# A change to a kernel

A Trainium2 kernel in raw Bass. Each change is traced through the code before it is run; then its result is given, and at the end why.

## The inputs

From the reference program:

~~~python
D_MODEL = 1024
BATCH = 1
SEQ = 2048
DEPTH = 1
MEM_LEN = 256
GLA_HEADS = 4
GLA_DK = D_MODEL // 16
GLA_DV = D_MODEL // 8
GLA_KW = GLA_HEADS * GLA_DK
GLA_WIDTH = GLA_HEADS * GLA_DV
GLA_GATE_RANK = 16
GLA_TAU = 16.0
GLA_CHUNK = 64
CONV_CH = D_MODEL // 4
CONV_WIDTH = 3
XA_HEADS = 4
XA_DH = D_MODEL // 16
XA_WIDTH = XA_HEADS * XA_DH
MIX_WIDTH = GLA_WIDTH + CONV_CH + XA_WIDTH
IN_SIZES = (GLA_KW, GLA_KW, GLA_WIDTH, GLA_WIDTH, GLA_GATE_RANK,
            CONV_CH, CONV_CH, CONV_CH, XA_WIDTH)
IN_COLS = sum(IN_SIZES)
D_FF = 4 * D_MODEL
LN_EPS = 1e-5
RMS_EPS = 1e-6
kernel_name = "hybrid_gla_shortconv_memxattn_deepnorm"
_drawn_inputs = setup_inputs
def setup_inputs(seed: int = 0) -> dict:
    key = jax.random.key(seed)
    ks = jax.random.split(key, 20)
    f32 = jnp.float32
    beta = (8.0 * DEPTH) ** -0.25
    def nrm(k, shape, scale):
        return jax.random.normal(k, shape, f32) * scale
    L = DEPTH
    return {
        "x": jax.random.normal(ks[0], (BATCH, SEQ, D_MODEL), f32),
        "mem": jax.random.normal(ks[1], (BATCH, MEM_LEN, D_MODEL), f32),
        "w_in": nrm(ks[2], (L, D_MODEL, IN_COLS), D_MODEL ** -0.5),
        "w_gate_up": nrm(ks[3], (L, GLA_GATE_RANK, GLA_KW), GLA_GATE_RANK ** -0.5),
        "b_gate": nrm(ks[4], (L, GLA_KW), 0.1),
        "conv_w": nrm(ks[5], (L, CONV_WIDTH, CONV_CH), CONV_WIDTH ** -0.5),
        "gla_norm_g": 1.0 + nrm(ks[6], (L, GLA_DV), 0.02),
        "w_mem_kv": nrm(ks[7], (L, D_MODEL, 2 * XA_WIDTH), D_MODEL ** -0.5),
        "w_out": nrm(ks[8], (L, MIX_WIDTH, D_MODEL), beta * MIX_WIDTH ** -0.5),
        "ln1_g": 1.0 + nrm(ks[9], (L, D_MODEL), 0.02),
        "ln1_b": nrm(ks[10], (L, D_MODEL), 0.02),
        "w_ff1": nrm(ks[11], (L, D_MODEL, D_FF), D_MODEL ** -0.5),
        "w_ff2": nrm(ks[12], (L, D_FF, D_MODEL), beta * D_FF ** -0.5),
        "ln2_g": 1.0 + nrm(ks[13], (L, D_MODEL), 0.02),
        "ln2_b": nrm(ks[14], (L, D_MODEL), 0.02),
    }
def setup_inputs(seed=0):
    import zlib
    import numpy as np
    out = dict(_drawn_inputs(seed))
    spreads = {}
    factors = {'b_gate': 6.1,
     'gla_norm_g': 22.899,
     'ln1_g': 2.734,
     'ln1_b': 2.766,
     'ln2_g': 7.522,
     'ln2_b': 7.883,
     'mem': 3.957,
     'w_mem_kv': 3.886}
    for name, (base, spread) in spreads.items():
        noise = np.random.default_rng([zlib.crc32(name.encode()), seed]).standard_normal(out[name].shape)
        drawn = base * np.exp(spread * noise) if base else spread * noise
        out[name] = __import__('jax').numpy.asarray(drawn.astype(out[name].dtype))
    for name, factor in factors.items():
        out[name] = (out[name] * factor).astype(out[name].dtype)
    return out
~~~

## The kernel

This version passes the check below. Parts that the changes do not touch are left out, as marked.

~~~python
from contextlib import ExitStack
import concourse.bass as bass
from concourse import mybir
F32 = mybir.dt.float32
F32R = mybir.dt.float32r
U8 = mybir.dt.uint8
ALU = mybir.AluOpType
ACT = mybir.ActivationFunctionType
AX_X = mybir.AxisListType.X
P = 128
BLK = 512
CH = 128
NCH = BLK // CH
LEVELS = [1, 2, 4, 8, 16, 32, 64]
DK, DV, HEADS = 64, 128, 4
RANK = 16
LN_EPS, RMS_EPS = 1e-5, 1e-6
ALPHA = 2.0 ** 0.25
TAU = 16.0
RAW = 2
RING = 4
J_OUT_A, J_XQ, J_Q, J_OUT_B, J_K, J_C0, J_H0, J_V = 0, 4, 6, 8, 12, 14, 15, 16
# ... lines 23 to 29 stand in the diff
K_ORDER = [3, 0, 2, 1]
K_READY = [2, 5, 6, 8]
ROWS_USED_B = 34
Y_TILE = [6, 7, 4, 0, 1, 5, 2, 3]
class Shared:
    pass
def three_products(pe):
    def three(dst, a_hi, a_lo, b_hi, b_lo, first, last, onto=False):
        pe.matmul(dst, a_hi, b_lo, start=first, stop=False, skip_group_check=onto)
        pe.matmul(dst, a_lo, b_hi, start=False, stop=False, skip_group_check=onto)
        return pe.matmul(dst, a_hi, b_hi, start=False, stop=last, skip_group_check=onto)
    return three
def hybrid_layer(nc, x, mem, w_in, w_gate_up, b_gate, conv_w, gla_norm_g, w_mem_kv, w_out,
                 ln1_g, ln1_b, w_ff1, w_ff2, ln2_g, ln2_b, normed, out):
    S, D = x.shape[1], x.shape[2]
    KT = D // P
    NBLK = S // BLK
    DFF = w_ff1.shape[2]
    M = mem.shape[1]
    HALF = S // 2
    NT = HALF // P
    assert (KT, NBLK, M, DFF) == (8, 4, 256, 4096)
    x_rows = x[0]
    out_rows = out[0]
    win_v = w_in[0].rearrange("(k p) n -> p k n", p=P)
    wout_v = w_out[0].rearrange("(k p) n -> p k n", p=P)
    wkv_v = w_mem_kv[0].rearrange("(k p) n -> p k n", p=P)
    w1_v = w_ff1[0].rearrange("(k p) n -> p k n", p=P)
    w2_rows = w_ff2[0]
    COL_Q, COL_V, COL_G = 0, 512, 1024
    COL_LOW = 1536
# ... lines 61 to 72 left out
    with ExitStack() as ctx:
        def sb(name, shape, dt=F32):
            return ctx.enter_context(nc.sbuf_tensor(name, shape, dt))
        def sem(name):
            return ctx.enter_context(nc.semaphore(name))
# ... lines 78 to 96 left out
        with ExitStack() as expand:
            def expand_sb(name, shape, dt=F32):
                return expand.enter_context(nc.sbuf_tensor(name, shape, dt))
# ... lines 100 to 109 left out
            with ExitStack() as late:
                ff.x_hi = late.enter_context(nc.sbuf_tensor("x_hi", [P, 4, 7, 512], F32R))
                ff.x_lo = late.enter_context(nc.sbuf_tensor("x_lo", [P, 4, 7, 512], F32R))
            with ExitStack() as early:
                early.enter_context(nc.sbuf_tensor("x_hi_first", [P, 3, 7, 512], F32R))
                x_ops2 = early.enter_context(nc.sbuf_tensor("x_ops2", [P, 1792], F32))
                early.enter_context(nc.sbuf_tensor("x_hi_rest", [P, 1792], F32))
                early.enter_context(nc.sbuf_tensor("x_lo_first", [P, 3, 7, 512], F32R))
                early.enter_context(nc.sbuf_tensor("x_lo_part", [P, 1560], F32))
                x_piece2 = early.enter_context(nc.sbuf_tensor("x_piece2", [P, 1024], F32))
            ff.w_raw = [raw[:, 0, :], raw[:, 1, :], w_b12[:, :], w_b22[:, :]]
            ff.x_piece_of = [x_piece, x_piece2]
            ff.x_ops_of = [ff.x_ops, x_ops2]
        with ExitStack() as contract:
            def contract_sb(name, shape, dt=F32):
                return contract.enter_context(nc.sbuf_tensor(name, shape, dt))
            contract_sb("expand_part", [P, 12288 + 3072])
            ff.acc = [contract_sb("acc0", [P, NT, D]), contract_sb("acc1", [P, NT, D])]
            ff.g1_row = contract_sb("g1_row", [P, D])
            ff.b1_row = contract_sb("b1_row", [P, D])
            ff.g2_row = contract_sb("g2_row", [P, D])
            ff.b2_row = contract_sb("b2_row", [P, D])
        rows = sb("rows", [P, 4, D])
        y_hi = sb("y_hi", [P, KT, BLK], F32R)
        y_lo = sb("y_lo", [P, KT, BLK], F32R)
        xT_hi = sb("xT_hi", [P, KT, BLK], F32R)
        xT_lo = sb("xT_lo", [P, KT, BLK], F32R)
        qT = sb("qT", [P, 2, BLK])
        kT = sb("kT", [P, 2, BLK])
        v_rows = sb("v_rows", [P, NCH, HEADS * DV])
        xqT = sb("xqT", [P, 2, BLK])
        u = sb("u", [P, 2, BLK + 2])
        gate = sb("gate", [P, 2, BLK])
        k_dec = sb("k_dec", [P, BLK])
        b_last = sb("b_last", [P, 2, NCH])
        decay_last = sb("decay_last", [P, 2, NCH])
        k_lev = sb("k_lev", [P, 5, BLK])
# ... lines 147 to 153 stand in the diff
        y_raw = sb("y_raw", [P, 2, BLK])
        xy_raw = sb("xy_raw", [P, 2, BLK])
        xp = sb("xp", [P, 4, M])
        xpT = sb("xpT", [P, 2, 4 * P])
        k_dec_rows = xp[:, 0:2, :].rearrange("p a (b n) -> p (a b) n", n=P)
        probs = xpT[:, 0, 0:2 * CH]
        mkT = sb("mkT", [P, 2, M])
        mv = sb("mv", [P, 2, 256])
        masks = sb("masks", [P, 6, 2 * 64], U8)
        low = sb("low", [P, KT, 2 * RANK], F32R)
        w_gate = sb("w_gate", [2 * RANK, 256])
        xmax, xnmax, xsum, xrec = (few[:, 4 * i:4 * i + 4] for i in range(4))
        taps = few[:, 16:22].rearrange("p (c w) -> p c w", c=2)
        gate_bias = few[:, 22:24]
        rms_g = few[:, 26:27]
        eps_rms = few[:, 27:28]
        lowT = y_raw[0:2 * RANK, 1, :]
        low_raw = gin[:, 0, 0:KT * RANK].rearrange("p (k n) -> p k n", k=KT)
        mask_f = gin[:, 1, 0:384].rearrange("p (l n) -> p l n", l=6)
        main_banks = ctx.enter_context(nc.psum_tensor("main", [P, RING, 512], F32))
# ... lines 174 to 181 stand in the diff
        main_free = [sem(f"main_free{i}") for i in range(RING)]
        sc_done = [sem(f"sc_done{i}") for i in range(2)]
        sc_free = [sem(f"sc_free{i}") for i in range(2)]
        ob_done, ob_free = sem("ob_done"), sem("ob_free")
        aux_done, aux_free = sem("aux_done"), sem("aux_free")
        x_landed = [sem(f"x_landed{i}") for i in range(4)]
        res_landed = [sem(f"res_landed{i}") for i in range(4)]
        stored = [sem(f"stored{i}") for i in range(4)]
        mem_landed = [sem(f"mem_landed{i}") for i in range(2)]
        small_landed, const_done, const_step = sem("small_landed"), sem("const_done"), sem("const_step")
        xt_hi_done = sem("xt_hi_done")
        low_hi_done, low_split = sem("low_hi_done"), sem("low_split")
        ln_stats, ln_rstd, ln_out = sem("ln_stats"), sem("ln_rstd"), sem("ln_out")
        soft_ready = sem("soft_ready")
        expo_ready, exp_ready, prep_ready = sem("expo_ready"), sem("exp_ready"), sem("prep_ready")
        sq_ready, rms_ready, on_ready = sem("sq_ready"), sem("rms_ready"), sem("on_ready")
        gin_ready, yraw_ready, yhi_ready, y_ready = sem("gin_ready"), sem("yraw_ready"), sem("yhi_ready"), sem("y_ready")
        xmax_ready, xp_ready = sem("xmax_ready"), sem("xp_ready")
        act_step, dve_step = sem("act_step"), sem("dve_step")
        ff.banks, ff.main_banks, ff.sc_banks = [sc[0], sc[1], ob, aux], main_banks, sc_banks
        ff.main, ff.xg_banks = main, [[sc[0], sc[1]], [ob, aux]]
        ff.col_landed = sem("col_landed")
        ff.x_piece_landed = [sem(f"x_piece_landed{i}") for i in range(2)]
        ff.xg_done, ff.x_evac, ff.x_sum = sem("xg_done"), sem("x_evac"), sem("x_sum")
        ff.x_hi_done, ff.x_lo_done = sem("x_hi_done"), sem("x_lo_done")
        ff.w1_landed = [sem(f"w1_landed{i}") for i in range(4)]
        ff.w_sum, ff.slot_used = sem("w_sum"), sem("slot_used")
        ff.sem, ff.raw, ff.w_hi, ff.w_lo, ff.ident, ff.eps_ln = sem, raw, w_hi, w_lo, ident, eps_ln
        ff.hi_done, ff.lo_done, ff.row_used = hi_done, lo_done, row_used
        ff.main_free, ff.main_done, ff.stored = main_free, main_done, stored
        ff.first_slot = 28 * NBLK + 4
# ... lines 213 to 215 left out
        block = ctx.enter_context(nc.Block())
        def mixer_blocks_over(eng):
# ... lines 218 to 221 left out
            eng.wait_ge(aux_done, AUX_USES * NBLK)
# ... lines 223 to 376 left out
        def _(pe):
# ... lines 378 to 399 left out
            def row_piece(t, j0, i, c, a_hi, a_lo, kt0):
# ... lines 401 to 407 left out
                tok = slice(P * c, P * c + P)
                for k in range(2):
                    ins = three(main[c][:, :], a_hi[:, kt0 + k, tok], a_lo[:, kt0 + k, tok], hi[:, k, :],
# ... lines 411 to 419 left out
            def aux_turn(t, use):
                pe.wait_ge(aux_free, AUX_USES * t + use)
            def transpose_k(t, hp):
                pe.wait_ge(prep_ready, 2 * t + hp + 1)
                aux_turn(t, AUX_GLA + AUX_PAIR * hp)
                for c in range(NCH):
                    ins = pe.transpose(aux[:, P * c:P * c + P], k_dec[:, CH * c:CH * c + CH], ident[:, :])
                ins.then_inc(aux_done, 1)
            def score(t, hp, c):
                tok = slice(CH * c, CH * c + CH)
                if c == 0:
                    pe.wait_ge(prep_ready, 2 * t + hp + 1)
                for e in range(2):
                    pe.wait_ge(sc_free[e], SC_USES * t + 2 + SC_GLA + 4 * hp + c)
                for l in range(7):
                    if l == 0:
                        k_side = kT[:, hp, tok]
                    elif l < 6:
                        k_side = k_lev[:, l - 1, tok]
                    else:
                        k_side = k_top[:, c, :]
                    for part in range(2 if l < 6 else 1):
                        keys = slice(64 * part, 64 * part + 64)
                        for e in range(2):
                            head = slice(64 * e, 64 * e + 64)
                            ins = pe.matmul(sc[e][keys, 64 * l:64 * l + 64], k_side[head, keys],
                                            q_lev[head, l, 64 * c:64 * c + 64], start=True, stop=True)
                for part in range(2):
                    keys = slice(64 * part, 64 * part + 64)
                    for e in range(2):
                        head = slice(64 * e, 64 * e + 64)
                        ins = pe.matmul(sc[e][keys, 448:449], gate[head, hp, CH * c + 64 * part:CH * c + 64 * part + 64],
                                        ones[head, 0:1], start=True, stop=True)
                        if part == 1:
                            ins.then_inc(sc_done[e], 1)
            def attend(t, hp, c):
                tok = slice(CH * c, CH * c + CH)
                for e in range(2):
                    pe.wait_ge(sc_free[e], SC_USES * t + 2 + SC_GLA + 4 * hp + c + 1)
                pe.wait_ge(ob_free, OB_USES * t + OB_GLA + 4 * hp + c)
                aux_turn(t, AUX_GLA + AUX_PAIR * hp + 1 + c)
                if hp == 0:
# ... lines 462 to 473 stand in the diff
                aux_turn(t, AUX_GLA + AUX_PAIR * hp + 5 + e)
                pe.wait_ge(sq_ready, 4 * t + 2 * hp + e + 1)
                pe.matmul(aux[:, :], ones[:, :], rr[:, e, :], start=True, stop=True).then_inc(aux_done, 1)
            def xattn_score(t, j):
                if j == 0:
                    for i in range(2):
                        pe.wait_ge(main_free[i], turn(t, J_XQ) + 1)
                for e in range(2):
                    pe.wait_ge(sc_free[e], SC_USES * t + 2 + SC_XA + 2 * j)
                for i in range(2):
                    for e in range(2):
                        ins = pe.matmul(sc[e][:, M * i:M * i + M], xqT[64 * e:64 * e + 64, i, P * j:P * j + P],
                                        mkT[64 * e:64 * e + 64, i, :], start=True, stop=True)
                        if i == 1:
                            ins.then_inc(sc_done[e], 1)
            def xattn_transpose(t, j):
                pe.wait_ge(xp_ready, 4 * t + j + 1)
                for m in range(2):
                    pe.wait_ge(sc_free[m], SC_USES * t + 2 + SC_XA + 2 * j + 1)
                    for h in range(4):
                        ins = pe.transpose(sc[m][:, P * h:P * h + P], xp[:, h, P * m:P * m + P], ident[:, :])
                    ins.then_inc(sc_done[m], 1)
            def xattn_attend(t, j):
                pe.wait_ge(sc_free[0], SC_USES * t + 2 + SC_XA + 2 * j + 2)
                pe.wait_ge(sc_free[1], SC_USES * t + 2 + SC_XA + 2 * j + 2)
                pe.wait_ge(ob_free, OB_USES * t + OB_XA + j)
                for i in range(2):
                    for m in range(2):
                        for e in range(2):
                            ins = pe.matmul(ob[64 * e:64 * e + 64, P * i:P * i + P],
# ... lines 504 to 506 left out
                ins.then_inc(ob_done, 1)
            def mixer_block(t, with_out):
# ... lines 509 to 519 left out
                for k in range(KT):
                    pe.matmul(aux[0:2 * RANK, :], low[:, k, :], xT_lo[:, k, :], start=k == 0, stop=False)
                    ins = pe.matmul(aux[0:2 * RANK, :], low[:, k, :], xT_hi[:, k, :], start=False, stop=k == KT - 1)
                ins.then_inc(aux_done, 1)
                for i in range(2):
                    column_tile(t, J_XQ + i)
                    aux_turn(t, AUX_GATE + i)
                    pe.matmul(aux[:, :], w_gate[:, P * i:P * i + P], lowT, start=True, stop=True
                              ).then_inc(aux_done, 1)
# ... lines 529 to 563 left out
                for c in range(1, NCH):
# ... lines 565 to 572 left out
                for c in range(NCH):
# ... lines 574 to 596 left out
            for i in range(2):
                pe.wait_ge(lo_done, 3 + i)
                for m in range(2):
                    for k in range(4):
                        tok = slice(P * m, P * m + P)
                        ins = three(main[2 + m][:, 0:256], xT_hi[:, 4 * i + k, tok], xT_lo[:, 4 * i + k, tok],
# ... lines 603 to 613 left out
            pe.wait_ge(ob_free, OB_USES * NBLK)
            pe.wait_ge(aux_free, AUX_USES * NBLK)
# ... lines 616 to 638 left out
        def _(act):
            def split(t, j):
                act.wait_ge(raw_landed[j % RAW], 16 * (raw_turn(t, j) + 1))
                reuse(act, t, j)
                act.activation(w_hi[:, j % RING, :], raw[:, j % RAW, :], ACT.Copy).then_inc(hi_done, 1)
# ... lines 644 to 647 left out
            def xT_part(n, uses, b, j):
                act.wait_ge(sc_done[b], uses + 1)
                act.activation(xT_hi[:, 4 * b:4 * b + 4, P * j:P * j + P],
                               sc[b][:, :].rearrange("p (k n) -> p k n", k=4), ACT.Copy).then_inc(xt_hi_done, 1)
# ... lines 652 to 659 left out
                    act.wait_ge(yraw_ready, 6 * t + {0: -1, 1: 0, 3: 2, 4: 3}[i])
            def y_part(t, i):
                if i < 2:
                    if not (isinstance(t, int) and t == 0):
                        tile_done(t, J_OUT_B + 3)
                    src = xy_raw[:, i, :]
                    act.wait_ge(ob_free, OB_USES * t + OB_XA + 4)
                else:
                    act.wait_ge(yraw_ready, 6 * t + i - 2 + 1)
                    src = y_raw[:, i % 2, :]
                act.activation(y_hi[:, Y_TILE[i], :], src, ACT.Copy).then_inc(yhi_ready, 1)
            def gate_copy(t, h, steps):
                act.wait_ge(aux_done, AUX_USES * t + AUX_GATE + h + 1)
                act.activation(gate[:, h, :], aux[:, :], ACT.Identity, bias=gate_bias[:, h:h + 1]
                               ).then_inc(aux_free, 1)
                act.wait_ge(aux_free, AUX_USES * t + AUX_GATE + h + 1)
                act.wait_ge(on_ready, 4 * t)
                steps.mark(act.activation(rr[:, h, :], gate[:, h, :], ACT.Abs))
                steps.settle()
                steps.mark(act.activation(rr[:, h, :], rr[:, h, :], ACT.Exp, scale=-1.0))
                steps.settle()
                act.activation(rr[:, h, :], rr[:, h, :], ACT.Ln, bias=ones[:, 0:1]).then_inc(soft_ready, 1)
            def exponentials_q(t, hp):
                act.wait_ge(expo_ready, 4 * t + 2 * hp + 1)
                act.activation(q_lev[:, :, :], q_lev[:, :, :], ACT.Exp, scale=1.0 / TAU).then_inc(exp_ready, 1)
            def exponentials_k(t, hp):
                act.wait_ge(expo_ready, 4 * t + 2 * hp + 2)
                for l in range(1, 6):
                    view = level_view(k_lev[:, l - 1, :], LEVELS[l])[:, :, 0:LEVELS[l]]
                    act.activation(view, view, ACT.Exp, scale=1.0 / TAU)
# ... lines 690 to 696 stand in the diff
                act.wait_ge(aux_done, AUX_USES * t + AUX_GLA + AUX_PAIR * hp + 1)
# ... lines 698 to 708 stand in the diff
                for e in range(2):
                    act.activation(rr[:, e, :], oT[:, e, :], ACT.Square).then_inc(sq_ready, 1)
            def inverse_rms(t, hp, e):
                use = AUX_USES * t + AUX_GLA + AUX_PAIR * hp + 5 + e
                act.wait_ge(aux_done, use + 1)
                act.activation(rr[:, e, :], aux[:, :], ACT.Ln, scale=1.0 / DV, bias=eps_rms[:, :]).then_inc(aux_free, 1)
                act.wait_ge(aux_free, use + 1)
                act.activation(rr[:, e, :], rr[:, e, :], ACT.Exp, scale=-0.5).then_inc(rms_ready, 1)
            def sigmoid(t, g, steps):
                tile_done(t, GATE_TILE[g])
                use = (1, 2, 4, 5)[g]
                gate_in(t, use)
                buf = gin[:, use % 2, :]
                steps.mark(act.activation(buf, main[GATE_TILE[g] % 4][:, :], ACT.Exp, scale=-1.0))
                steps.settle()
                steps.mark(act.activation(buf, buf, ACT.Ln, bias=ones[:, 0:1]))
                steps.settle()
                act.activation(buf, buf, ACT.Exp, scale=-1.0).then_inc(gin_ready, 1)
            def conv_c(t, ch):
                j = (J_C0, J_C1)[ch]
                tile_done(t, j)
                gate_in(t, 3 * ch)
                act.activation(gin[:, ch, :], main[j % 4][:, :], ACT.Copy).then_inc(main_free[j % 4], 1)
            def copy_tile(t, j, dst, scale=1.0):
                tile_done(t, j)
                act.activation(dst, main[j % 4][:, :], ACT.Copy, scale=scale).then_inc(main_free[j % 4], 1)
            def normalise(t, c, steps):
                act.wait_ge(ln_stats, 4 * (t - 1) + c + 1)
                steps.mark(act.activation(rstd[:, c:c + 1], mvar[:, c, 1:2], ACT.Ln, bias=eps_ln[:, :]))
                steps.settle()
                steps.mark(act.activation(rstd[:, c:c + 1], rstd[:, c:c + 1], ACT.Exp, scale=-0.5))
                steps.settle()
                steps.mark(act.activation(nmean[:, c:c + 1], nmean[:, c:c + 1], ACT.Copy, scale=rstd[:, c:c + 1]))
# ... lines 742 to 744 left out
            def mixer_block(t, with_out, steps):
# ... lines 746 to 751 left out
                        split(0, J_Q + j - 1)
                if with_out:
                    next_split(t, J_OUT_A + 3)
                act.wait_ge(aux_done, AUX_USES * t + AUX_LOW + 1)
                act.wait_ge(y_ready, 8 * t)
                act.activation(lowT, aux[0:2 * RANK, :], ACT.Copy).then_inc(aux_free, 1)
                for i in range(2):
                    copy_tile(t, J_XQ + i, xqT[:, i, :], DK ** -0.5)
                    gate_copy(t, i, steps)
                    next_split(t, J_XQ + i)
                copy_tile(t, J_Q, qT[:, 0, :], DK ** -0.5)
                next_split(t, J_Q)
                for j in range(4):
                    act.wait_ge(xmax_ready, 4 * t + j + 1)
                    for e in range(2):
                        act.wait_ge(sc_done[e], SC_USES * t + 2 + SC_XA + 2 * j + 1)
                        for i in range(2):
                            ins = act.activation(xp[:, 2 * i + e, :], sc[e][:, M * i:M * i + M], ACT.Exp,
                                                 bias=xnmax[:, 2 * e + i:2 * e + i + 1],
                                                 accum_out=xsum[:, 2 * i + e:2 * i + e + 1])
                        ins.then_inc(sc_free[e], 1)
                    act.wait_ge(sc_done[0], SC_USES * t + 2 + SC_XA + 2 * j + 2)
                    act.activation(xpT[:, 0, :], sc[0][:, :], ACT.Copy).then_inc(sc_free[0], 1)
                    if j == 0:
                        copy_tile(t, J_Q + 1, qT[:, 1, :], DK ** -0.5)
                        next_split(t, J_Q + 1)
                    elif with_out:
                        next_split(t, J_OUT_B + j - 1)
                    elif j >= 2:
                        copy_tile(t, J_K + j - 2, kT[:, j - 2, :])
                        next_split(t, J_K + j - 2)
# ... lines 783 to 789 stand in the diff
                    next_split(t, J_OUT_B + 3)
                    copy_tile(t, J_K, kT[:, 0, :])
                    next_split(t, J_K)
                y_part(t, 0)
                y_part(t, 1)
                if with_out:
                    copy_tile(t, J_K + 1, kT[:, 1, :])
                    next_split(t, J_K + 1)
                conv_c(t, 0)
                next_split(t, J_C0)
                next_split(t, J_H0)
                if with_out:
                    for c in range(4):
                        normalise(t, c, steps)
                copy_k_dec(t, 0)
                for i in range(3):
                    next_split(t, J_V + i)
                for i in range(4):
                    copy_tile(t, J_V + i, v_rows[:, i, :])
                next_split(t, J_V + 3)
                copy_o(t, 0, 0)
                copy_o(t, 0, 1)
                next_split(t, J_B0)
                copy_o(t, 0, 2)
                sigmoid(t, 0, steps)
                exponentials_q(t, 1)
                copy_o(t, 0, 3)
                square(t, 0)
                exponentials_k(t, 1)
                next_split(t, J_G0)
                inverse_rms(t, 0, 0)
# ... lines 821 to 854 left out
            act.activation(low[:, :, 0:RANK], low_raw, ACT.Copy).then_inc(low_hi_done, 1)
            for i in range(4):
                act.wait_ge(main_done, i + 1)
                if i < 2:
                    act.activation(mkT[:, i, :], main[i][:, 0:M], ACT.Copy).then_inc(main_free[i], 1)
                    split(0, 4 + i)
                else:
                    act.activation(mv[:, i - 2, :], main[i][:, 0:256], ACT.Copy).then_inc(main_free[i], 1)
# ... lines 863 to 901 left out
        def _(dve):
# ... lines 903 to 910 left out
            def xT_part(n, b, j):
                dve.wait_ge(xt_hi_done, n + 1)
                dst = (slice(None), slice(4 * b, 4 * b + 4), slice(P * j, P * j + P))
                dve.tensor_tensor(xT_lo[dst], sc[b][:, :].rearrange("p (k n) -> p k n", k=4), xT_hi[dst].bitcast(F32),
                                  ALU.subtract).then_inc(sc_free[b], 1)
            def log_decays(t, hp, steps):
# ... lines 917 to 920 left out
                for c in range(NCH):
                    steps.mark(dve.tensor_tensor_scan(gate[:, hp, CH * c:CH * c + CH], ones[:, :],
                                                      gate[:, hp, CH * c:CH * c + CH], 0.0, ALU.mult, ALU.add))
                steps.settle()
                steps.mark(dve.tensor_copy(b_last[:, hp, :], gate[:, hp, CH - 1:BLK:CH]))
# ... lines 926 to 936 left out
            def exponents_k(t, hp):
# ... lines 938 to 942 left out
                dve.tensor_tensor(k_dec[:, :].rearrange("p (c w) -> p c w", w=CH),
                                  b_last[:, hp, :].unsqueeze(2).to_broadcast([P, NCH, CH]),
                                  gate[:, hp, :].rearrange("p (c w) -> p c w", w=CH), ALU.subtract
                                  ).then_inc(expo_ready, 1)
            def decayed(t, hp):
                for j in (J_Q + hp, J_K + hp):
                    dve.wait_ge(main_free[j % 4], turn(t, j) + 1)
                dve.wait_ge(exp_ready, 4 * t + 2 * hp + 1)
                for l, s in enumerate(LEVELS):
                    dst = q_lev[:, l, :].rearrange("p (n w) -> p n w", w=s)
                    dve.tensor_tensor(dst, dst, level_view(qT[:, hp, :], s)[:, :, s:2 * s], ALU.mult)
                dve.wait_ge(exp_ready, 4 * t + 2 * hp + 2)
                dve.tensor_tensor(gate[:, hp, :], qT[:, hp, :], kT[:, hp, :], ALU.mult)
                for l, s in enumerate(LEVELS[1:], 1):
                    dve.tensor_tensor(k_side(l), k_side(l), level_view(kT[:, hp, :], s)[:, :, 0:s], ALU.mult)
                dve.tensor_tensor(q_dec[:, :], q_dec[:, :], qT[:, hp, :], ALU.mult)
                dve.tensor_tensor(k_dec[:, :], k_dec[:, :], kT[:, hp, :], ALU.mult).then_inc(prep_ready, 1)
            def mask_scores(t, hp, c, steps):
                use = SC_USES * t + 2 + SC_GLA + 4 * hp + c + 1
                if isinstance(t, int) and t == 0 and hp == 0 and c == 0:
                    dve.wait_ge(const_done, 3)
                for e in range(2):
                    dve.wait_ge(sc_done[e], use)
                    steps.mark(dve.tensor_scalar(probs[:, CH * e:CH * e + CH], ident[:, :], sc[e][:, 448:449],
                                                 None, ALU.mult))
                steps.settle()
                steps.mark(dve.tensor_copy(level_view(probs[0:64, :], 64)[:, :, 64:128], sc_banks[0:64, :, 384:448]))
                for l, s in enumerate(LEVELS[:6]):
                    steps.settle()
                    dve.nop(nofuse=True)
                    dst = probs.rearrange("p (e n w) -> p e n w", e=2, w=2 * s)[:, :, :, s:2 * s]
                    mask = masks[:, l, :].rearrange("p (e n w) -> p e n w", e=2, w=s)
                    src = sc_banks[:, :, 64 * l:64 * l + 64].rearrange("p e (n w) -> p e n w", w=s)
                    if l < 5:
                        steps.mark(dve.copy_predicated(dst, mask, src))
                        continue
                    for e in range(2):
# ... lines 980 to 991 stand in the diff
                    dve.scalar_tensor_tensor(out=oT[:, e, :], in0=oT[:, e, :], scalar=rms_g[:, 0:1], in1=rr[:, e, :],
                                             op0=ALU.mult, op1=ALU.mult).then_inc(on_ready, 1)
            def silu(t, g):
                j, use = GATE_TILE[g], (1, 2, 4, 5)[g]
                buf = gin[:, use % 2, :]
                dve.wait_ge(gin_ready, 4 * t + g + 1)
                dve.tensor_tensor(buf, buf, main[j % 4][:, :], ALU.mult).then_inc(main_free[j % 4], 1)
            def y_place(t, i):
                dve.wait_ge(y_ready, 8 * t + max(i - 1, 2))
            def gated(t, g):
                j, use, i = GATE_TILE[g], (1, 2, 4, 5)[g], (3, 4, 6, 7)[g]
                dve.wait_ge(on_ready, 4 * t + g + 1)
                dve.wait_ge(main_free[j % 4], turn(t, j) + 1)
                y_place(t, i)
                dve.tensor_tensor(y_raw[:, i % 2, :], oT[:, g % 2, :], gin[:, use % 2, :], ALU.mult
                                  ).then_inc(yraw_ready, 1)
            def conv_input(t, ch, j, steps):
                steps.mark(dve.tensor_copy(u[:, ch, 0:2], u[:, ch, BLK:BLK + 2]))
                steps.settle()
                tile_done(t, j)
                c_tile = J_C0 if ch == 0 else J_C1
                dve.wait_ge(main_free[c_tile % 4], turn(t, c_tile) + 1)
                dve.tensor_tensor(u[:, ch, 2:BLK + 2], gin[:, ch, :], main[j % 4][:, :], ALU.mult
                                  ).then_inc(main_free[j % 4], 1)
            def conv(t, ch, j, steps):
                acc = y_raw[:, ch, :]
                h_tile = J_H0 if ch == 0 else J_H1
                dve.wait_ge(main_free[h_tile % 4], turn(t, h_tile) + 1)
                y_place(t, 2 + 3 * ch)
                steps.mark(dve.tensor_scalar(acc, u[:, ch, 0:BLK], taps[:, ch, 0:1], None, ALU.mult))
                for w in (1, 2):
                    steps.settle()
                    steps.mark(dve.scalar_tensor_tensor(out=acc, in0=u[:, ch, w:w + BLK], scalar=taps[:, ch, w:w + 1],
                                                        in1=acc, op0=ALU.mult, op1=ALU.add))
                steps.settle()
                tile_done(t, j)
                dve.tensor_tensor(acc, acc, main[j % 4][:, :], ALU.mult).then_inc(yraw_ready, 1)
                dve.wait_ge(yraw_ready, 6 * t + 3 * ch + 1)
                dve.tensor_copy(xmax[:, 0:1], main[j % 4][:, 0:1]).then_inc(main_free[j % 4], 1)
            def output_tile(t, j0, half, c):
# ... lines 1032 to 1035 left out
                dve.scalar_tensor_tensor(out=dst, in0=dst, scalar=ALPHA, in1=main[c][:, :],
                                         op0=ALU.mult, op1=ALU.add).then_inc(main_free[c], 1)
            def statistics(t, j0, c, steps):
# ... lines 1039 to 1045 left out
                dve.tensor_scalar(nmean[:, c:c + 1], mvar[:, c, 0:1], -1.0, None, ALU.mult).then_inc(ln_stats, 1)
            def softmax_max(t, j, steps):
# ... lines 1048 to 1052 left out
                dve.tensor_scalar(xnmax[:, :], xmax[:, :], -1.0, None, ALU.mult).then_inc(xmax_ready, 1)
            def softmax_norm(t, j, steps):
# ... lines 1055 to 1058 left out
                for h in range(4):
                    ins = dve.tensor_scalar(xp[:, h, :], xp[:, h, :], xrec[:, h:h + 1], None, ALU.mult)
                ins.then_inc(xp_ready, 1)
            def mixer_block(t, with_out, steps):
# ... lines 1063 to 1123 left out
                mask_scores(t, 0, 3, steps)
                exponents_q(t, 1)
                exponents_k(t, 1)
                silu(t, 0)
                update_state(t, 0, 3)
                next_split(t, J_B0)
                decayed(t, 1)
                next_split(t, J_G0)
                next_split(t, J_G1)
                mask_scores(t, 1, 0, steps)
                normalise_o(t, 0)
                gated(t, 0)
                silu(t, 1)
                gated(t, 1)
                update_state(t, 1, 0)
                mask_scores(t, 1, 1, steps)
                next_split(t, J_C1)
                conv_input(t, 1, J_H1, steps)
                update_state(t, 1, 1)
                mask_scores(t, 1, 2, steps)
                next_split(t, J_H1)
                update_state(t, 1, 2)
                mask_scores(t, 1, 3, steps)
                conv(t, 1, J_B1, steps)
                update_state(t, 1, 3)
                next_split(t, J_B1)
                silu(t, 2)
                next_split(t, J_G2)
                normalise_o(t, 1)
                gated(t, 2)
                silu(t, 3)
# ... lines 1155 to 1161 stand in the diff
            for m in range(2):
                for b in range(2):
                    xT_part(2 * m + b, b, m)
            split(0, 2)
            split(0, 3)
            dve.wait_ge(low_hi_done, 1)
            dve.tensor_tensor(low[:, :, RANK:2 * RANK], low_raw, low[:, :, 0:RANK].bitcast(F32), ALU.subtract
                              ).then_inc(low_split, 1)
            split(0, 4)
            split(0, 5)
            dve.wait_ge(const_done, 2)
            steps = Steps(dve, dve_step, 0)
            mixer_block(0, False, steps)
            assert steps.count == DVE_STEPS_FIRST, steps.count
            for t in range(1, NBLK):
                steps = Steps(dve, dve_step, DVE_STEPS_FIRST + DVE_STEPS * (t - 1))
                mixer_block(t, True, steps)
                assert steps.count == DVE_STEPS, steps.count
            steps = Steps(dve, dve_step, DVE_STEPS_FIRST + DVE_STEPS * (NBLK - 1))
            split(NBLK, 4)
            x_sums(dve, ff, 0)
            split(NBLK, 5)
            x_sums(dve, ff, 1)
            x_low(dve, ff, 0)
            x_sums(dve, ff, 2)
            x_low(dve, ff, 1)
            split(NBLK, 6)
            x_sums(dve, ff, 3)
            x_low(dve, ff, 2)
            for c in range(4):
                output_tile(NBLK, 0, 0, c)
# ... lines 1193 to 1245 left out
    use = PIECE_USE[q] if q < X_STEPS else q - 3
# ... lines 1247 to 1279 left out
def x_parts(ff, q):
    kt, tok = q // 2, slice(256 * (q % 2), 256 * (q % 2) + 256)
    ops = ff.x_ops_of[piece_set(q)][:, 0:1792].rearrange("p (o n) -> p o n", o=7)
    return ops, ff.x_hi[:, kt, :, tok], ff.x_lo[:, kt, :, tok]
def x_high(act, ff, q):
# ... lines 1285 to 1288 left out
    act.activation(hi, ops, ACT.Copy).then_inc(ff.x_hi_done, 1)
# ... lines 1290 to 1297 left out
def slot_high(act, ff, m):
# ... lines 1299 to 1313 left out
    act.activation(ff.w_hi[:, n % RING, :], slot_tile(ff, m), ACT.Copy).then_inc(ff.hi_done, 1)
def slot_sum(dve, ff, m):
# ... lines 1316 to 1318 left out
    if o == 1:
        dve.wait_ge(ff.w1_landed[1], 16 * (chunk + 1))
        dve.wait_ge(ff.w1_landed[3], 16 * (chunk + 1))
        dve.tensor_tensor(s14, b21, b22, ALU.add).then_inc(ff.w_sum, 1)
# ... lines 1323 to 1339 left out
def feed_forward(nc, block, ff, w1_v, w2_rows, normed, out_rows, ln1_g, ln1_b, ln2_g, ln2_b, HALF, NT):
# ... lines 1341 to 1371 left out
    def back_tile(r):
        at, o = (slice(2 * (r % 2), 2 * (r % 2) + 2), X_OF[r // 2])
# ... lines 1374 to 1459 left out
    def _(pool):
        for chunk in range(HALF_CHUNKS):
# ... lines 1462 to 1465 left out
            kt, tok = chunk // 2, slice(256 * (chunk % 2), 256 * (chunk % 2) + 256)
            pool.dma_start(ff.xop_dram[:, kt, :, tok], ff.x_ops[:, 0:1792].rearrange("p (o n) -> p o n", o=7)
# ... lines 1468 to 1510 left out
        for row in (g1_row, b1_row):
            pool.tensor_scalar(row[:, :], row[:, :], ALPHA, None, ALU.mult).then_inc(row_scaled, 1)
        pool.wait_ge(row_scaled, 2)
        def init(hf):
            for i, (c, d) in enumerate(INIT_ORDER):
                if hf == 0 and i < 4:
                    load_acc(0, 4 + i, 8 + i)
                cols = slice(512 * d, 512 * d + 512)
                pool.wait_ge(acc_landed[hf][c], 16)
                pool.tensor_tensor(acc[hf][:, c, cols], acc[hf][:, c, cols], g1_row[:, cols], ALU.mult
                                   ).then_inc(init_step, 1)
                pool.wait_ge(init_step, 16 * hf + i + 1)
                pool.tensor_tensor(acc[hf][:, c, cols], acc[hf][:, c, cols], b1_row[:, cols], ALU.add
                                   ).then_inc(init_done, 1)
        def finish(hf, c):
            n = NT * hf + c + 1
            pool.wait_ge(ln_out, n)
            pool.tensor_tensor(acc[hf][:, c, :], acc[hf][:, c, :], g2_row[:, :], ALU.mult).then_inc(scale_step, 1)
            pool.wait_ge(scale_step, n)
            pool.tensor_tensor(acc[hf][:, c, :], acc[hf][:, c, :], b2_row[:, :], ALU.add).then_inc(out_ready, 1)
# ... lines 1531 to 1547 left out
    def _(pe):
        three = three_products(pe)
        def expand(chunk):
            a, b = pairs[chunk % 2], pairs[1 - chunk % 2]
            for o in range(PRODUCTS):
# ... lines 1553 to 1573 left out
                for f in range(2):
                    cols = slice(P * f, P * f + P)
# ... lines 1576 to 1584 left out
        def piece(hf, p, k, t):
            n = FIRST + EXPAND_SLOTS + CONTRACT_SLOTS * hf + KF * p + k
            bank = groups[(hf + p) % 2 if p < 6 else hf][t]
            tok = slice(P * t, P * t + P)
            return three(bank[:, :], w_hi[:, n % RING, tok], w_lo[:, n % RING, tok],
# ... lines 1590 to 1618 left out
    def _(act):
        def snapshot(chunk, i, src):
# ... lines 1621 to 1628 left out
            act.activation(tile[:, :, :], src[:, :, :], ACT.Copy).then_inc(snap_done, 1)
# ... lines 1630 to 1634 left out
        def x_back_high(r):
# ... lines 1636 to 1638 left out
            act.activation(hi, raw, ACT.Copy).then_inc(x_back_hi, 1)
        def normalise(hf, c):
# ... lines 1641 to 1645 left out
            act.activation(nmean[:, c:c + 1], nmean[:, c:c + 1], ACT.Copy, scale=rstd[:, c:c + 1]
# ... lines 1647 to 1706 left out
    def _(dve):
# ... lines 1708 to 1713 left out
        def join_statistics(c):
# ... lines 1715 to 1719 left out
            dve.tensor_scalar(nmean[:, c:c + 1], mvar[:, c, 0:1], -1.0, None, ALU.mult).then_inc(ln_stats, 1)
# ... lines 1721 to 1724 left out
        def completed(chunk, i, src, tile):
            dve.wait_ge(slot_used, PRODUCTS * chunk + 4 + i)
            dve.wait_ge(snap_done, 3 * chunk + 3)
            dve.tensor_tensor(tile[:, :, :], src[:, :, :], tile[:, :, :], ALU.add).then_inc(z_done, 1)
# ... lines 1729 to 1740 left out
        def add(hf, p, t):
# ... lines 1742 to 1746 left out
            dve.tensor_tensor(dst, dst, bank[:, :], ALU.add).then_inc(fo_free, 1)
        for chunk in range(CHUNKS):
# ... lines 1749 to 1775 left out
            dve.tensor_tensor(h_s1[:, :, :], z12[:, :, :], z22[:, :, :], ALU.add).then_inc(hs_ready, 1)
# ... lines 1777 to 1788 left out
        for hf in range(2):
            for p in range(PRODUCTS):
                for k in range(KF):
                    s = CONTRACT_SLOTS * hf + KF * p + k
                    if k == 0 and s > 0:
                        h0, p0 = (hf, p - 1) if p else (hf - 1, 6)
                        dve.wait_ge(slot_used, product_done(h0, p0))
                        for t in range(4):
                            add(h0, p0, t)
# ... lines 1798 to 1806 left out
        for t in range(4):
            dve.wait_ge(fo_last, t + 1)
            add(1, 6, t)
# ... lines 1810 to 1812 left out
        for i, c in enumerate(range(TAIL, NT)):
            dve.wait_ge(ln_out, NT + c + 1)
            dve.tensor_tensor(acc[1][:, c, :], acc[1][:, c, :], g2_row[:, :], ALU.mult).then_inc(tail_step, 1)
            dve.wait_ge(tail_step, i + 1)
            dve.tensor_tensor(acc[1][:, c, :], acc[1][:, c, :], b2_row[:, :], ALU.add).then_inc(tail_ready, 1)
# ... lines 1818 to 1831 left out
    B, S, D = inputs["x"].shape
# ... lines 1833 to 1837 left out
~~~

## The check

Each version is built for the chip and then run in the instruction-level simulator with its race detector on. The run must end, and the outputs must be finite and agree with the reference within bounds. A version can fail by a data race, a semaphore race, a deadlock, NaN or inf, wrong values, a read of memory that it has not written, or a refusal by the build. The simulator fills memory that was never written with NaN and refuses most reads of bytes that still belong to an earlier tile.

## Change 1, to the kernel above

~~~diff
--- before.py
+++ after.py
@@ -23,7 +23,7 @@
 J_B0, J_G0, J_G1, J_C1, J_H1, J_B1, J_G2, J_G3 = range(20, 28)
 GATE_TILE = [J_G0, J_G1, J_G2, J_G3]
 SC_XT, SC_XA, SC_GLA, SC_USES = 0, 4, 12, 20
-OB_XA, OB_GLA, OB_USES = 0, 4, 12
+OB_XA, OB_GLA, OB_USES, OB_DONE = 0, 4, 12, 20
 AUX_LOW, AUX_GATE, AUX_GLA, AUX_PAIR, AUX_USES = 0, 1, 3, 7, 17
 ACT_STEPS_FIRST, ACT_STEPS = 12, 24
 DVE_STEPS_FIRST, DVE_STEPS = 96, 108
@@ -147,7 +147,7 @@
         k_top = sb("k_top", [P, NCH, 64])
         q_lev = sb("q_lev", [P, 7, BLK // 2])
         q_dec = sb("q_dec", [P, BLK])
-        state = sb("state", [P, 2, 2, DV])
+        state = sb("state", [P, 2, DV])
         oT = sb("oT", [P, 2, BLK])
         rr = sb("rr", [P, 2, BLK])
         gin = sb("gin", [P, 2, BLK])
@@ -174,8 +174,8 @@
         main = [main_banks[:, i, :] for i in range(RING)]
         sc_banks = ctx.enter_context(nc.psum_tensor("sc", [P, 2, 512], F32))
         sc = [sc_banks[:, i, :] for i in range(2)]
-        ob = ctx.enter_context(nc.psum_tensor("ob", [P, 512], F32))
-        aux = ctx.enter_context(nc.psum_tensor("aux", [P, 512], F32))
+        o_banks = ctx.enter_context(nc.psum_tensor("o", [P, 2, 512], F32))
+        ob, aux = (o_banks[:, i, :] for i in range(2))
         raw_landed = [sem(f"raw_landed{i}") for i in range(RAW)]
         hi_done, lo_done, row_used = sem("hi_done"), sem("lo_done"), sem("row_used")
         main_done = sem("main_done")
@@ -462,12 +462,13 @@
                     pe.wait_ge(main_free[c], turn(t, J_V) + 1)
                 for e in range(2):
                     vh = v_rows[:, c, DV * (2 * hp + e):DV * (2 * hp + e) + DV]
-                    pe.matmul(ob[:, DV * e:DV * e + CH], vh, probs[:, CH * e:CH * e + CH], start=True, stop=False)
-                    ins = pe.matmul(ob[:, DV * e:DV * e + CH], state[:, hp, e, :], q_dec[:, tok],
-                                    start=False, stop=True)
-                ins.then_inc(ob_done, 1)
+                    pe.matmul(o_banks[:, e, 0:CH], vh, probs[:, CH * e:CH * e + CH], start=True, stop=False)
                 for e in range(2):
-                    ins = pe.matmul(aux[64 * e:64 * e + 64, 0:DV], k_dec_rows[:, c, 64 * e:64 * e + 64],
+                    head = slice(64 * e, 64 * e + 64)
+                    pe.matmul(o_banks[:, e, 0:CH], state[head, hp, :], q_dec[head, tok], start=False, stop=True
+                              ).then_inc(ob_done, 1)
+                for e in range(2):
+                    ins = pe.matmul(aux[64 * e:64 * e + 64, DV:2 * DV], k_dec_rows[:, c, 64 * e:64 * e + 64],
                                     v_rows[:, c, DV * (2 * hp + e):DV * (2 * hp + e) + DV], start=True, stop=True)
                 ins.then_inc(aux_done, 1)
             def mean_square(t, hp, e):
@@ -690,7 +691,7 @@
                 act.activation(k_top[:, :, :], k_top[:, :, :], ACT.Exp, scale=1.0 / TAU)
                 act.activation(k_dec[:, :], k_dec[:, :], ACT.Exp, scale=1.0 / TAU)
                 if hp == 1:
-                    act.wait_ge(ob_done, OB_USES * t + OB_GLA + 4)
+                    act.wait_ge(ob_done, OB_DONE * t + OB_XA + 4 + 8)
                 act.activation(q_dec[:, :], gate[:, hp, :], ACT.Exp, scale=1.0 / TAU)
                 act.activation(decay_last[:, hp, :], b_last[:, hp, :], ACT.Exp, scale=1.0 / TAU).then_inc(exp_ready, 1)
             def copy_k_dec(t, hp):
@@ -698,11 +699,10 @@
                 act.activation(k_dec_rows[:, :, :], aux[:, :].rearrange("p (c n) -> p c n", c=NCH), ACT.Copy
                                ).then_inc(aux_free, 1)
             def copy_o(t, hp, c):
-                act.wait_ge(ob_done, OB_USES * t + OB_GLA + 4 * hp + c + 1)
+                act.wait_ge(ob_done, OB_DONE * t + OB_XA + 4 + 2 * (4 * hp + c) + 2)
                 if c == 0:
                     act.wait_ge(yraw_ready, 6 * t + 3 * hp)
-                act.activation(oT[:, :, CH * c:CH * c + CH], ob[:, 0:2 * CH].rearrange("p (e n) -> p e n", e=2),
-                               ACT.Copy).then_inc(ob_free, 1)
+                act.activation(oT[:, :, CH * c:CH * c + CH], o_banks[:, :, 0:CH], ACT.Copy).then_inc(ob_free, 1)
             def square(t, hp):
                 act.wait_ge(on_ready, 4 * t + 2 * hp)
                 act.wait_ge(ob_free, OB_USES * t + OB_GLA + 4 * hp + 4)
@@ -783,7 +783,7 @@
                     if j == 1:
                         exponentials_q(t, 0)
                         exponentials_k(t, 0)
-                    act.wait_ge(ob_done, OB_USES * t + OB_XA + j + 1)
+                    act.wait_ge(ob_done, OB_DONE * t + OB_XA + j + 1)
                     act.activation(xy_raw[:, :, P * j:P * j + P], ob[:, 0:2 * P].rearrange("p (i n) -> p i n", i=2),
                                    ACT.Copy).then_inc(ob_free, 1)
                 if with_out:
@@ -980,12 +980,8 @@
                         dve.copy_predicated(dst[:, e], mask[:, e], src[:, e]).then_inc(sc_free[e], 1)
             def update_state(t, hp, c):
                 dve.wait_ge(aux_done, AUX_USES * t + AUX_GLA + AUX_PAIR * hp + 1 + c + 1)
-                for e in range(2):
-                    r = slice(64 * e, 64 * e + 64)
-                    ins = dve.scalar_tensor_tensor(out=state[r, hp, e, :], in0=state[r, hp, e, :],
-                                                   scalar=decay_last[r, hp, c:c + 1], in1=aux[r, 0:DV],
-                                                   op0=ALU.mult, op1=ALU.add)
-                ins.then_inc(aux_free, 1)
+                dve.scalar_tensor_tensor(out=state[:, hp, :], in0=state[:, hp, :], scalar=decay_last[:, hp, c:c + 1],
+                                         in1=aux[:, DV:2 * DV], op0=ALU.mult, op1=ALU.add).then_inc(aux_free, 1)
             def normalise_o(t, hp):
                 for e in range(2):
                     dve.wait_ge(rms_ready, 4 * t + 2 * hp + e + 1)
@@ -1155,7 +1151,7 @@
                 gated(t, 3)
                 next_split(t, J_G3)
             dve.memset(k_lev[:, :, :], 0.0)
-            dve.memset(state[:, :, :, :], 0.0)
+            dve.memset(state[:, :, :], 0.0)
             dve.memset(u[:, :, :], 0.0)
             split(0, 0)
             split(0, 1)
~~~

### Trace

1. The hunks in order.
- `OB_DONE = 20` is a new count per block for `ob_done`.
- `state` goes from `[P,2,2,DV]` to `[P,2,DV]`: 2048 to 1024 bytes per partition.
- `ob` and `aux` become banks 0 and 1 of one PSUM tensor `o_banks`.
- `attend` on PE: head e writes `o_banks[:, e, 0:CH]`, so head 1 lands in the `aux` bank. The state product has K=64. `ob_done` rises twice per attend. The `k_dec_rows` product moves to `aux` columns 128:256.
- ACT: `exponentials_k`, `copy_o` and the cross-attention copy have new `ob_done` targets, and `copy_o` reads both banks.
- DVE: `update_state` is one instruction over 128 partitions reading `aux[:, 128:256]`, and the state memset is reshaped.

2. Semaphore arithmetic. Do the two increments per attend match the new targets? Per block there are 4 increments from `xattn_attend` and 8 attends of 2, which makes 20. For t=0, hp=0, c=0 the target is 0+4+0+2=6, reached by the second state matmul of the first attend. For c=3 it is 12. For t=1, hp=1, c=3 it is 20+4+14+2=40, the block's last. `exponentials_k` for hp=1 waits for 12 at t=0, the end of attend c=3 of hp=0, so the `q_dec` reads have ended. Cross attention waits for 20t+j+1, with j=3 giving 4. All increments come from PE matmuls, which complete in program order by the Trainium skill's TensorE page, so no count is ambiguous. `ob_free` keeps one increment per copy, 12 per block, and PE still uses `OB_USES` for it. The counts agree. Lines 218 to 220 may hold another wait on `ob_done`; they are left out, but the printed `aux_done` wait after them covers the last GLA work of PE.

3. The state product. Formerly `state[:, hp, e, :]` held zeros in the other head's rows, since only `state[r, hp, e, :]` was updated. Now `state[head, hp, :]` and `q_dec[head, tok]` contract over exactly the 64 live rows. For e=0 these are rows 0-63 and for e=1 rows 64-127, both operands starting at the same partition. The sum is the same, and the row tile starts 0 and 64 are legal.

4. Accumulation bits. Does any `start=True` fall between the two halves of an output group? The order is: values e=0 into bank ob (start), values e=1 into bank aux (start), state e=0 into ob, state e=1 into aux (accumulates), then `aux[0:64, 128:256]` and `aux[64:128, 128:256]`, each with start. The latter clear bits of bank aux only after the head 1 group has ended, and bits are not data, so columns 0:128 keep their values. The two updates lie in different quadrants and each is a single matmul. The values are right. The two state products use different row tiles, but they write different banks, so the warning about row tiles sharing a bank is respected between them. The next product into aux has K=128 and uses all rows.

5. `update_state`. The operands are SBUF `state[:, hp, :]` [128,128], PSUM `aux[:, 128:256]` [128,128], and the pointer scalar `decay_last[:, hp, c:c+1]`. There is one PSUM tensor input and all start at partition 0. `aux[0:64]` holds head 0 and `aux[64:128]` head 1, matching the rows of `k_dec`. The memset to 0.0 covers the whole of the new `state`. It is legal and written before use.

6. Reuse of the aux bank by later turns. Can a later use overwrite `aux[:, 0:128]` before `copy_o` has read it? Attend c+1 waits for `ob_free` of 12t + 4 + 4hp + c+1, the copy of c. After c=3 the next aux use is `mean_square`, waiting for `sq_ready`, and `square` waits for `ob_free` of 4hp+4 more copies, so copy 3 is done. `transpose_k` for hp=1 takes use 3+7, whose turn needs both mean-square turns freed. Bytes are therefore never overwritten early.

7. Bank sharing inside one attend. Is the ACT read of bank aux ordered with the following PE writes of bank aux? PE runs:
`pe.matmul(o_banks[:, e, 0:CH], state[head, hp, :], ...).then_inc(ob_done, 1)`
and, with no wait after e=1,
`pe.matmul(aux[64 * e:64 * e + 64, DV:2 * DV], ...)` twice, the second raising `aux_done`.
ACT runs `act.wait_ge(ob_done, ... + 2)` and then reads `o_banks[:, :, 0:CH]`, both banks and all four quadrants. At t=0, hp=0, c=0, `ob_done` reaches 6 on state e=1; ACT may read bank aux at once while PE writes columns 128:256 of the same bank. `copy_o` has no wait on `aux_done`, and PE has none on `ob_free` there. `yraw_ready` at c=0 comes from DVE and orders neither. The bytes are disjoint, 0:512 against 512:1024 of the bank, but the Trainium skill's PSUM page says that a PE write and a ScalarE read in one bank and quadrant collide even at disjoint columns. Formerly ACT read only bank `ob` here, and the update wrote only `aux`, so no pair shared a bank.

8. A second pair. `update_state` on DVE waits only for `aux_done` and reads bank aux; `copy_o` waits only for `ob_done` and reads bank aux. Neither waits for the other within turn c. By the same page, reads against reads by ScalarE and VectorE collide too. This recurs in all 8 attends of all 4 blocks. DVE often reaches `update_state` after other work, and ACT reaches `copy_o` after splits, so actual overlap varies, but no ordering exists.

9. The space left by `state`. `oT`, `rr`, `gin` and later tensors shift down by 1024 bytes, while `x_piece2` and `x_ops2`, laid out in the earlier stack, keep their addresses. `x_lo_part` of 1560 floats looks chosen to line a buffer up with mixer tensors. A shift could place an early feed-forward load over a live tensor. The base sizes in lines 100 to 109 and the load waits are left out, so this stays open.

10. Weighing. The counts, accumulation and values close. The fault met first is step 7: from the first attend of block 0, the PE update product and the ACT output copy share the aux bank with nothing ordering them; step 8 adds the ACT and DVE reads, and step 9 is only a possibility. The forecast is a PSUM bank conflict reported as a race. A pass remains possible only if the detector compares bytes rather than banks.

Verdict before the run: it fails with a data race (chance of passing: 17 in 100).

### Result

The version failed with a data race.

~~~text
PsumBankConflict: PSUM bank conflict (core 0): Activation READ(o) and the earlier PE WRITE(o) both use PSUM bank 7, partitions 0-31, and nothing orders them: the earlier instruction is PE instruction #569 and engine Activation is only synchronized with PE instructions through #568.
Prior Instruction I-1303 :  PE Matmult out=[dt.float32@o_set+640:[[1024, 64], [1, 128]]] in=[dt.float32@v_rows_set:[[2048, 128], [1, 128]], dt.float32@xp_set:[[1024, 128], [1, 64]]] start_tensor_calc=True stop_tensor_calc=True tile_size=(128, 64) tile_position=(0, 0) 
Current Instruction I-6162 : ACT Activation wait:S[yraw_ready]>=0 out=[dt.float32@oT_set:[[1024, 128], [512, 2], [1, 128]]] in=[dt.float32@o_set:[[1024, 128], [512, 2], [1, 128]], 0, 1, 0] func=ActivationFunctionType.Copy  update:S[ob_free]++1
~~~

## Trying a fix

Step 7 found it: PE #569 is the first `k_dec_rows` update product (o+640, 64 columns of PE tile), while `copy_o`'s count stops at the state product, #568. This repair orders PE's aux writes before that read, and also separates step 8's ACT and DVE reads.

~~~diff
--- before.py
+++ after.py
@@ -462,4 +462,8 @@
                     pe.wait_ge(main_free[c], turn(t, J_V) + 1)
                 for e in range(2):
+                    ins = pe.matmul(aux[64 * e:64 * e + 64, DV:2 * DV], k_dec_rows[:, c, 64 * e:64 * e + 64],
+                                    v_rows[:, c, DV * (2 * hp + e):DV * (2 * hp + e) + DV], start=True, stop=True)
+                ins.then_inc(aux_done, 1)
+                for e in range(2):
                     vh = v_rows[:, c, DV * (2 * hp + e):DV * (2 * hp + e) + DV]
                     pe.matmul(o_banks[:, e, 0:CH], vh, probs[:, CH * e:CH * e + CH], start=True, stop=False)
@@ -468,8 +472,4 @@
                     pe.matmul(o_banks[:, e, 0:CH], state[head, hp, :], q_dec[head, tok], start=False, stop=True
                               ).then_inc(ob_done, 1)
-                for e in range(2):
-                    ins = pe.matmul(aux[64 * e:64 * e + 64, DV:2 * DV], k_dec_rows[:, c, 64 * e:64 * e + 64],
-                                    v_rows[:, c, DV * (2 * hp + e):DV * (2 * hp + e) + DV], start=True, stop=True)
-                ins.then_inc(aux_done, 1)
             def mean_square(t, hp, e):
                 aux_turn(t, AUX_GLA + AUX_PAIR * hp + 5 + e)
@@ -981,4 +981,5 @@
             def update_state(t, hp, c):
                 dve.wait_ge(aux_done, AUX_USES * t + AUX_GLA + AUX_PAIR * hp + 1 + c + 1)
+                dve.wait_ge(ob_free, OB_USES * t + OB_GLA + 4 * hp + c + 1)
                 dve.scalar_tensor_tensor(out=state[:, hp, :], in0=state[:, hp, :], scalar=decay_last[:, hp, c:c + 1],
                                          in1=aux[:, DV:2 * DV], op0=ALU.mult, op1=ALU.add).then_inc(aux_free, 1)
~~~

The second `ob_done` increment now follows every aux write of an attend, and `update_state` starts after the copy, so PE, ACT and DVE take bank aux in turn. The head 1 start clears only bits of the finished update. No count changes. The new DVE wait could deadlock in left-out orders, though `silu(t, 0)` already precedes `update_state(t, 0, 3)`. The shifted SBUF layout remains open. A pass is more likely than not. Chance of passing: 66 in 100.

The patched version failed with a data race.

~~~text
RaceCondition: Single-core race (core 0)
READ(masks) without proper synchronization with prior op WRITE(x_piece2) that updates x_piece_landed1 to 48, but this READ only waited on x_piece_landed1 >= 0. The prior op is SDMA packets on SWDGE queue 0 (qPoolDynamic) engines 0,1,2,3,4,5,6,7,8,9,10,11,12,13,14,15 (#61 on engine 0).
Prior Instruction I-558 :  PL DMACopy out=[dt.float32@x_piece2_set+512:[[1024, 128], [256, 2], [1, 128]]] in=[dt.float32@normed_dram_set+786432:[[1024, 128], [131072, 2], [1, 128]]] queue=qPoolDynamic mode=Copy oob_is_err=True cce_op=AluOpType.bypass single_packet=False ant_dge_precooked=False  update:S[x_piece_landed1]+=16
Current Instruction I-9283 : DVE CopyPredicated out=[dt.float32@xpT_set+1:[[1024, 128], [2, 128]]] in=[dt.uint8@masks_set:[[768, 128], [1, 128]], dt.float32@sc_set:[[1024, 128], [512, 2], [1, 64]]]  update:S[dve_step]++1
~~~

### A second try, on top of the first

The first fault is gone: no bank conflict on o is reported, and a fault it hid now shows, step 9's possibility. DVE reads `masks` (`mask_scores`, level 0) while the Pool DMA that raises x_piece_landed1 to 48 writes `x_piece2` from its float 512, bytes 2048 on; DVE has waited for 0. `state` fell from 2*2*128*4 = 2048 to 1024 bytes, so every later mixer tensor, `masks` included, moved down 1024, while `x_piece2` in the early stack stayed; its 4096 bytes now reach `masks`. That load likely overlaid only dead tensors before. This repair restores the old offsets of everything after `state`. Padding there does so; shortening `x_lo_part` would move `x_piece2` alone, and a wait would leave `masks` overwritten.

~~~diff
--- before.py
+++ after.py
@@ -149,4 +149,5 @@
         q_dec = sb("q_dec", [P, BLK])
         state = sb("state", [P, 2, DV])
+        sb("state_pad", [P, 2, DV])
         oT = sb("oT", [P, 2, BLK])
         rr = sb("rr", [P, 2, BLK])
~~~

The pad takes 2*128*4 = 1024 bytes, so `oT` through `masks` and beyond return to the addresses of the passing kernel, and `x_piece2` and `x_ops2` overlay what they did there. The total equals the old one, so space is safe. The compact `state` and its single update stay. Remaining risk: a dependency in left-out lines that relied on the old order of the update product and `aux_done`, or a later bank conflict still hidden. Chance of passing: 83 in 100.

The patched version passed the check.

The pass confirms the first try's reordering and new wait together with the pad. No run tested any one alone, and nothing was run on a chip. The patch cures both faults. It gives up the overlap of `update_state` with `copy_o`, and the 1024 bytes freed.

"a wait would leave `masks` overwritten" is true of a DVE wait; a Pool wait for the last mask read could order it, with the load moved behind that block's `y_low` calls. Which tensors `x_piece2` overlaid was guessed.

## Why change 1 failed

The Trainium skill's PSUM page decides the first fault: different engines must be kept apart by bank and 32-partition quadrant, so disjoint columns do not help. Before the change, the output copy and the update product used different banks, and that protected these lines.

The second fault follows another rule: tensors of separate stacks may share addresses only while their uses are ordered. Before the change, the offsets after `state` kept that load off `masks`.

A chip could be harmed by the first fault where the accesses overlap in time: the page measures error 1004 and mostly wrong read data. No chip run is shown.

The trace in hindsight. Step 7 decided the first failure. Step 8's second pair is real by the PSUM page, though no message names it; in the patched version `update_state` waits for the `ob_free` that `copy_o` raises. Step 8's clause that `copy_o` waits only for `ob_done` is false at c = 0, where it also waits for `yraw_ready`; its count of all 8 attends rests on engine orders that are partly left out.

The result settles step 10's doubt: between engines in PSUM the checker compares banks, not bytes. Step 9, which step 10 called only a possibility, proved to be a second fault: the first try's run met a load into `x_piece2` that races with the read of `masks`, and with `state_pad` the check passes. Step 10's last sentence is therefore false: a detector that compared only bytes would still have met that race.

To carry over. When a change places an output in a PSUM bank that another product also uses, check every access to that bank by one engine against every access by another, reads against reads included, by bank and quadrant rather than by columns. A semaphore raised before the last write to the bank does not cover that write. When a tensor changes size, check also what the shifted tensors after it now share addresses with.
